# A change to a kernel

A Trainium2 kernel in raw Bass. Each change is traced through the code before it is run; then its result is given, and at the end why.

## The inputs

From the reference program:

~~~python
D_MODEL = 1024
BATCH = 1
SEQ = 1024
DEPTH = 2
SSM_WIDTH = D_MODEL // 2
SSM_GROUP = 16
SSM_GROUPS = SSM_WIDTH // SSM_GROUP
SSM_STATE = 64
DT_MIN = 1e-3
DT_MAX = 1e-1
N_HEADS = 8
QK_NOPE = 64
QK_ROPE = 32
QK_DIM = QK_NOPE + QK_ROPE
V_DIM = 64
Q_LORA = 256
KV_LORA = 128
ROPE_BASE = 10000.0
Q_BLOCK = 128
D_FF = -(-8 * D_MODEL // (3 * 256)) * 256
N_MOD = 6
EPS = 1e-6
IN_SIZES = (SSM_WIDTH, Q_LORA, KV_LORA, QK_ROPE, D_MODEL, D_MODEL)
IN_COLS = SSM_WIDTH + Q_LORA + KV_LORA + QK_ROPE + 2 * D_MODEL
kernel_name = "hybrid_s5_mla_adaln_trunk"
~~~

The reference program's inputs, by name, type and shape:

~~~text
x: float32 [1, 1024, 1024]
c: float32 [1, 1024]
positions: int32 [1, 1024]
w_ada: float32 [2, 1024, 6144]
b_ada: float32 [2, 6144]
norm1_g: float32 [2, 1024]
w_in: float32 [2, 1024, 2976]
ssm_a_re: float32 [2, 32, 64]
ssm_a_im: float32 [2, 32, 64]
ssm_log_dt: float32 [2, 32]
ssm_b_re: float32 [2, 32, 64, 16]
ssm_b_im: float32 [2, 32, 64, 16]
ssm_c_re: float32 [2, 32, 16, 64]
ssm_c_im: float32 [2, 32, 16, 64]
ssm_d: float32 [2, 512]
w_glu: float32 [2, 512, 512]
b_glu: float32 [2, 512]
w_a_out: float32 [2, 512, 1024]
q_norm_g: float32 [2, 256]
w_uq: float32 [2, 256, 768]
kv_norm_g: float32 [2, 128]
w_uk: float32 [2, 128, 512]
w_uv: float32 [2, 128, 512]
w_b_out: float32 [2, 512, 1024]
w_out: float32 [2, 1024, 1024]
norm2_g: float32 [2, 1024]
w_gate: float32 [2, 1024, 2816]
w_up: float32 [2, 1024, 2816]
w_down: float32 [2, 2816, 1024]
final_g: float32 [1024]
~~~

## The kernel

This version passes the check below. Parts that the changes do not touch are left out, as marked.

~~~python
from contextlib import ExitStack
import math
import numpy as np
import concourse.bass as bass
from concourse import mybir
from concourse.alu_op_type import AluOpType as ALU
ACT = mybir.ActivationFunctionType
F32 = mybir.dt.float32
F32R = mybir.dt.float32r
BF16 = mybir.dt.bfloat16
I32 = mybir.dt.int32
P = 128
# ... lines 13 to 27 left out
    def __init__(self, sem, per_layer, before=0):
        self.sem, self.per_layer, self.before = sem, per_layer, before
    def at(self, l, n):
        return l * self.per_layer + (n + self.before)
# ... lines 32 to 48 left out
def column_rows(c, b_ada, norm1_g, norm2_g, b_glu, q_norm_g, kv_norm_g, final_g):
    rows = np.zeros((P, b_ada.shape[0], ROWS), np.float32)
# ... lines 51 to 67 left out
def trunk(nc, x, c, positions, pos_q, row_consts, state_space, rope_const, w_ada, w_in, w_glu, w_a_out, w_uq, w_uk, w_uv,
          w_b_out, w_out, w_gate, w_up, w_down, out):
    DEPTH, _, D = w_ada.shape
    SEQ = x.shape[1]
    KT = D // P
    TT = SEQ // P
    HALF = SEQ // 2
# ... lines 75 to 85 left out
    U_U = 0
# ... lines 87 to 96 left out
    U_FFN = 50
    UNITS = U_FFN + 2
# ... lines 99 to 109 stand in the diff
    assert UNITS % 2 == 0
    xs_dram = nc.dram_tensor("xs_scratch", (P, KT, SEQ), F32, kind="Internal").ap()
# ... lines 112 to 114 left out
    mask_dram = nc.dram_tensor("mask_scratch", (P, TT, SEQ), BF16, kind="Internal").ap()
# ... lines 116 to 119 left out
    with ctx:
# ... lines 121 to 131 left out
        mean_col, eps_col, sgn, nsgn = (columns[:, j:j + 1] for j in range(4))
# ... lines 133 to 138 left out
        a1 = sb("a1", [P, KT])
        a2 = sb("a2", [P, KT])
# ... lines 141 to 175 left out
        x_sb = sb("x_sb", [P, KT, SEQ])
# ... lines 177 to 192 left out
        sq_sum = sb("sq_sum", [P, SEQ])
        place(24)
        sq_ring = sb("sq_ring", [P, 4, HALF])
# ... lines 196 to 198 left out
        rb = sb("rb", [P, SEQ])
# ... lines 200 to 306 left out
        half = sb("half", [P, SEQ])
# ... lines 308 to 312 left out
        ps = ctx.enter_context(nc.psum_tensor("ps", [P, 8, 512], F32))
# ... lines 314 to 316 left out
        def count(name, per_layer, before=0, credit=0):
            counter = Count(ctx.enter_context(nc.semaphore(name)), per_layer, before + credit)
            if credit:
                credits.append((counter, credit))
            return counter
# ... lines 322 to 341 left out
        sq_ready = [count("sq0_ready", 2 * KT), count("sq1_ready", 2 * KT)]
        sq_added = [count("sq0_added", 2 * (KT - 1)), count("sq1_added", 2 * (KT - 1))]
        sq_mm = count("sq_mm", 4)
# ... lines 345 to 351 stand in the diff
        out_half = count("out_half", 2)
        pcol_ready = count("pcol_ready", 1)
# ... lines 354 to 437 left out
        slot_used = [count("slot0_used", 2 * LAST + 1), count("slot1_used", 2 * LAST),
# ... lines 439 to 442 left out
        e_hi = count("e_hi", 16)
        e1_ready = count("e1_ready", 4)
        e_ready = count("e_ready", 12)
# ... lines 446 to 453 left out
        fin_t = count("fin_t", 0)
        out_done = count("out_done", 0)
        def wait(eng, counter, l, n):
            if counter.at(l, n) > 0:
                eng.wait_ge(counter.sem, counter.at(l, n))
# ... lines 459 to 475 left out
        PLAIN = [(lambda t: t, lambda t: t)]
# ... lines 477 to 486 left out
        def block_number(f, name):
            if f == 1:
                return PLAIN_BLOCKS.index(name)
            return 9 * (f - 1) - 3 + (LAST_BLOCKS if f == LAST else BLOCKS).index(name)
        def block_slot(f, name):
# ... lines 492 to 498 stand in the diff
        def block_view(tile, s, j=None):
            view = tile[:, s // 2, (s % 2) * HALF:(s % 2 + 1) * HALF]
            return view if j is None else view[:, j * P:(j + 1) * P]
        def block_hi_part(act, l, f, name, i=0):
            s, r = block_slot(f, name), RAW_SLOT[name]
            if name in SUMS:
                act.wait_ge(block_sum.sem, block_sum.at(l, 4 * (f - 2) + SUMS.index(name) + 1) + 8 * i)
            else:
                act.wait_ge(blocks_loaded[r].sem, blocks_loaded[r].at(l, 16 * f) + 32 * i)
            if f == 1 and name in ("A12", "A22"):
                act.wait_ge(unit_used.sem, unit_used.at(l, U_FFN + 1 + (name == "A22")))
            else:
                act.wait_ge(slot_used[s].sem, slot_used[s].at(l, block_free(f, name)) + SLOT_STEP[s] * i)
            act.activation(block_view(whi, s), blocks[:, r, :], ACT.Copy).then_inc(block_hi.sem, 1)
        def block_lo_part(pool, l, f, name, i=0):
            s, r = block_slot(f, name), RAW_SLOT[name]
            pool.wait_ge(block_hi.sem, block_hi.at(l, block_number(f, name) + 1) + 18 * i)
            pool.tensor_tensor(block_view(wlo, s), blocks[:, r, :], block_view(whi, s).bitcast(F32), ALU.subtract)\
                .then_inc(block_lo.sem, 1)
        def tail_hi_part(act, l, name):
            r, j = RAW_SLOT[name], TAIL_PLACE[name]
            act.wait_ge(blocks_loaded[r].sem, blocks_loaded[r].at(l, 16 * (LAST + name.endswith("END"))))
            act.wait_ge(slot_used[1].sem, slot_used[1].at(l, 2 * LAST - 1))
            act.activation(e1_hi[:, j, :], blocks[:, r, :], ACT.Copy).then_inc(block_hi.sem, 1)
        def tail_lo_part(pool, l, name):
            r, j = RAW_SLOT[name], TAIL_PLACE[name]
            pool.wait_ge(block_hi.sem, block_hi.at(l, block_number(LAST, name) + 1))
            pool.wait_ge(slot_used[0].sem, slot_used[0].at(l, 2 * LAST + 1))
            pool.tensor_tensor(e3_hi[:, j, :], blocks[:, r, :], e1_hi[:, j, :].bitcast(F32), ALU.subtract)\
                .then_inc(block_lo.sem, 1)
        def split_hi(act, l, n, q=0, pieces=PLAIN):
            s = n % 2
            act.wait_ge(raw_loaded[s].sem, raw_loaded[s].at(l, 32 * (n // 2 + 1)) + 32 * q)
            if l and n == 0:
                act.wait_ge(slot_used[1].sem, slot_used[1].at(l - 1, 2 * LAST))
            elif l and n == 1:
                act.wait_ge(slot_used[2].sem, slot_used[2].at(l - 1, 3 * LAST + 1))
# ... lines 536 to 540 left out
        def split_lo(pool, l, n, q=0, pieces=PLAIN):
            s = n % 2
            pool.wait_ge(w_hi_done.sem, w_hi_done.at(l, n + 1) + 2 * q)
            for dst, src in pieces:
                last = pool.tensor_tensor(dst(wlo[:, s, :]), src(raw[:, s, :]), dst(whi[:, s, :].bitcast(F32)),
                                          ALU.subtract)
            last.then_inc(w_lo_done.sem, 1)
# ... lines 548 to 566 left out
        STEPS = 2 * TT * PAIRS
        U_ORDER = ((2, 0), (2, 1), (0, 0), (0, 1), (1, 0), (1, 1), (3, 0), (3, 1))
        U_BANK = ((2, 3), (4, 5), (0, 1), (7, 6))
# ... lines 570 to 575 stand in the diff
            if o == 3:
                return t_late[:, (k + 4) % 8, :]
            return t_ring[:, h_number(o, k) % 4, :]
# ... lines 579 to 599 left out
        def half_cols(t):
            return slice(t * HALF, (t + 1) * HALF)
        def tile_products(pe, s, bank, hi, lo, kts, n_cols=P, col=0, first=True, last=True):
# ... lines 603 to 605 left out
            for wk, xk in kts:
                end = products(pe, [ps[:, bank, :], ps[:, bank + 1, :]], view_h[:, wk, col:col + P],
# ... lines 608 to 883 left out
        def _(pool):
# ... lines 885 to 888 left out
            def add_squares(l, occ, t, k):
                wait(pool, sq_ready[t], l, KT * occ + k + 1)
                if k == 1:
                    wait(pool, sq_mm, l, 2 * occ + t - 1)
                else:
                    wait(pool, sq_added[t], l, (KT - 1) * occ + k - 1)
                total = sq_sum[:, half_cols(t)]
                pool.tensor_tensor(total, sq_ring[:, 2 * t, :] if k == 1 else total, sq_ring[:, 2 * t + k % 2, :],
                                   ALU.add).then_inc(sq_added[t].sem, 1)
            for l in range(DEPTH):
# ... lines 899 to 951 left out
                def head_norm(i, head):
                    rows, n = slice(64 * head, 64 * head + 64), 2 * i + head
# ... lines 954 to 956 left out
                def head_lo(i, head):
                    rows, n = slice(64 * head, 64 * head + 64), 2 * i + head
# ... lines 959 to 1008 left out
                for n in range(KT - 2):
                    split_lo(pool, l, U_OUT + n + 2)
                    if n:
                        for t in range(2):
                            add_squares(l, 1, t, n)
                add_squares(l, 1, 0, KT - 2)
                add_squares(l, 1, 0, KT - 1)
                split_lo(pool, l, U_FFN)
# ... lines 1017 to 1023 stand in the diff
                    pool.tensor_tensor(lo, value, hi.bitcast(F32), ALU.subtract).then_inc(e_ready.sem, 1)
                def unit_lows(f, i=0):
                    for name in BLOCKS[4:]:
                        block_lo_part(pool, l, f, name, i)
                    for name in BLOCKS[:3 if f == LAST - 1 else 4]:
# ... lines 1029 to 1047 stand in the diff
                    for f in (2, 3):
                        unit_lows(f, i)
                unit_lows(LAST - 1)
                for name in LAST_BLOCKS[3:]:
                    if name in TAIL_PLACE:
                        tail_lo_part(pool, l, name)
                    else:
# ... lines 1055 to 1064 stand in the diff
            def mean_squares(l, o):
                occ, half = divmod(o, 2)
                wait(pe, sq_added[half], l, (KT - 1) * (occ + 1))
                for t in range(4 * half, 4 * half + 4):
                    last = pe.matmul(ps[:, 6, t:t + 1], sq_sum[:, t * P:(t + 1) * P], mean_col[:, :],
                                     start=True, stop=True)
                last.then_inc(sq_mm.sem, 1)
            def norm_scale(l, o):
# ... lines 1073 to 1079 stand in the diff
            for half in range(2):
                if half:
                    wait(pe, std_ready, 0, 1)
                for k in range(KT):
                    pe.wait_ge(sq_ready[half].sem, k + 1)
                    for t in range(4):
# ... lines 1086 to 1088 left out
                        if t == 2 and k == KT - 1:
                            last.then_inc(sq_added[half].sem, 1)
                    if k == KT - 1:
                        last.then_inc(sq_mm.sem, 1)
                    elif k:
                        last.then_inc(sq_added[half].sem, 1)
                    if half and k == 3:
                        norm_scale(0, 0)
            for l in range(DEPTH):
# ... lines 1098 to 1111 left out
                for k in range(U_FIRST):
                    wait(pe, h_ready, l, h_number(0, k) + 1)
                    u_products(k, [(ct, 0) for ct in U_TILES])
# ... lines 1115 to 1120 stand in the diff
                    last = u_products(k, [(ct, 1) for ct in U_TILES])
                    if k % 2:
# ... lines 1123 to 1161 left out
                def s5_part(h):
                    b, part = divmod(h - S5_LAG[l], 4)
                    if 0 <= b < 8 and part != 2:
                        (batch_transposes, batch_states, None, batch_outputs)[part](b)
                def half_unit(u, b, half):
                    end = tile_products(pe, u % 2, b, h_hi, h_lo, [(k, k) for k in range(4 * half, 4 * half + 4)],
# ... lines 1168 to 1184 left out
                def latent_squares(side):
                    wait(pe, lat_sq_ready, l, 1 + 2 * side)
                    tiles = LATENTS[side]
                    for a in tiles:
                        for t in range(TT):
                            last = pe.matmul(ps[:, 2 * side, t:t + 1], lat_sq[:, LAT_SQ[a], t * P:(t + 1) * P], mean_col[:, :],
                                             start=(a == tiles[0] and t == 0), stop=(a == tiles[-1]),
                                             skip_group_check=True)
# ... lines 1193 to 1315 left out
                for a in range(2):
                    unit_ready(pe, l, U_GLU + a)
                    for kts in (Y_ORDER[:2], Y_ORDER[2:]) if a == 0 else (Y_ORDER,):
                        if a == 0:
                            wait(pe, y_ready, l, 2 if kts[0] == 0 else 4)
                        for nn in range(2):
                            if 2 * a + nn == 3:
                                wait(pe, o_sum, l, 4 * PAIRS)
                            for k in kts:
                                end = glu_products(a, nn, k)
                            if kts[-1] == Y_ORDER[-1]:
                                end[1].then_inc((glu_mm, unit_used)[nn].sem, 1)
                for t in range(KT):
# ... lines 1329 to 1337 left out
                    for k in range(4):
                        if t == 0:
                            wait(pe, yg_ready, l, k + 1)
                        end = tile_products(pe, j, 4 * j, yg_hi, yg_lo, [(k, k)], first=(k == 0), last=(k == 3))
                    end[1].then_inc(unit_used.sem, 1)
                for n in range(KT - 2):
                    unit_ready(pe, l, U_OUT + n)
                    wait(pe, wo_ev, l, n - 1)
                    for k in range(KT):
                        if n == 0:
                            wait(pe, mg_ready, l, KT if k == KT - 1 else KT - 1)
                        end = tile_products(pe, n % 2, 2 * (n % 2), mg_hi, mg_lo, [(k, k)],
# ... lines 1350 to 1376 left out
                def block_product(f, name, i, banks):
# ... lines 1378 to 1380 left out
                    for j, (x_h, x_l) in enumerate(FACTORS[name]):
# ... lines 1382 to 1384 left out
                        end = pe.matmul(bank, w_l, x_h, start=False, stop=(j == 3), skip_group_check=added)
                    end.then_inc(slot_used[s].sem, 1)
                def down_tiles(f, i, banks, tiles):
                    side = (f - 1) % 2
                    for d in tiles:
# ... lines 1390 to 1397 left out
                        end = products(pe, [ps[:, b, :], ps[:, b + 1, :]], block_view(whi, s, d % 4),
# ... lines 1399 to 1401 left out
                        end[1].then_inc((slot_used[s] if d % 4 == 3 else dn_mm).sem, 1)
                def ffn_unit(f, i=0):
                    up_banks, down_banks = 4 * (f % 2), 4 - 4 * (f % 2)
                    pe.wait_ge(dn_ev.sem, dn_ev.at(l, KT * (f - 2) + 7) + 2 * KT * i)
                    block_product(f, "A11", i, up_banks)
# ... lines 1407 to 1409 left out
                    block_product(f, "S1", i, up_banks)
                    pe.wait_ge(p1_copied.sem, p1_copied.at(l, f - 1) + 2 * i)
# ... lines 1412 to 1422 stand in the diff
                        wait(pe, e_ready, l, 12)
                    pe.wait_ge(c_sum.sem, c_sum.at(l, 5 * (f - 2) + 2) + 10 * i)
                    block_product(f, "A22", i, up_banks)
                    down_tiles(f, i, down_banks, (6, 7))
                    pe.wait_ge(c_sum.sem, c_sum.at(l, 5 * (f - 2) + 3) + 10 * i)
                    block_product(f, "S4", i, up_banks)
                def plain_part(name, t):
                    if t == 0:
                        block_ready(1, name, 0)
                    s, k = PLAIN_SLOT[name], 4 * (name in ("A12", "A22"))
                    bank = ps[:, 4 + t + 2 * (name in ("A21", "A22")), :]
                    for j in range(4):
                        w_h, w_l, cols_ = block_view(whi, s, j), block_view(wlo, s, j), half_cols(t)
                        pe.matmul(bank, w_h, h_hi[:, k + j, cols_], start=k + j == 0, stop=False)
                        pe.matmul(bank, w_h, h_lo[:, k + j, cols_], start=False, stop=False)
                        end = pe.matmul(bank, w_l, h_hi[:, k + j, cols_], start=False, stop=k + j == KT - 1)
# ... lines 1439 to 1453 stand in the diff
                    plain_part("A22", 1)
                def tail_products(half, d, part):
                    j, hid = TAIL_PLACE[f"DN{d // 4}" + ("", "_END")[part]], 1 - LAST % 2 if part == 0 else LAST % 2
                    cols_ = slice((d % 4) * P, (d % 4 + 1) * P)
                    end = products(pe, [ps[:, TAIL_BANK[half][d], :]], e1_hi[:, j, cols_], e3_hi[:, j, cols_],
                                   [(hid_hi[hid][:, half_cols(half)], hid_lo[hid][:, half_cols(half)])],
                                   part == 0, part == 1)[0]
                    if part:
# ... lines 1462 to 1467 stand in the diff
                    block_product(LAST, "A11", 0, 4)
                    pe.wait_ge(dn_ev.sem, dn_ev.at(l, KT * (LAST - 1)))
                    block_product(LAST, "S1", 0, 4)
                    pe.wait_ge(p1_copied.sem, p1_copied.at(l, LAST - 1))
                    block_product(LAST, "A12", 0, 4)
# ... lines 1473 to 1490 left out
                    for d in (4, 5):
                        tail_products(0, d, 1)
                    for d in (6, 7):
                        bank_evicted(d - 6)
                        for part in range(2):
# ... lines 1496 to 1502 stand in the diff
                            bank_evicted(before)
# ... lines 1504 to 1518 stand in the diff
                            unit_ready(pe, l, U_FFN + w_i)
                        wait(pe, h_ready, l, KT * (2 + t) + k + 1)
                        last = tile_half(pe, w_i, 2 * w_i + t, t, h_hi, h_lo, k, k == 0, k == KT - 1)
                        if t and k == 3:
                            last.then_inc(slot_used[2 * w_i].sem, 1)
# ... lines 1524 to 1544 left out
                with pe.Fori(0, (LAST - 3) // 2) as i:
                    for f in (2, 3):
# ... lines 1547 to 1561 stand in the diff
            def copy(dst, src):
                return act.activation(dst, src, ACT.Copy)
# ... lines 1564 to 1568 left out
            def square(l, occ, t, k, tile=None):
                wait(act, sq_added[t], l, (KT - 1) * occ + (max(k - 2, 1) if k >= 2 else 0))
                act.activation(sq_ring[:, 2 * t + k % 2, :], x_sb[:, k if tile is None else tile, half_cols(t)], ACT.Square)\
                    .then_inc(sq_ready[t].sem, 1)
            def norm_std(l, o):
                t = 4 * (o % 2)
                wait(act, sq_mm, l, o + 1)
                act.activation(std[:, 0, t:t + 4], ps[:, 6, t:t + 4], ACT.Sqrt, bias=eps_col[:, :])\
# ... lines 1577 to 1583 stand in the diff
                act.activation(h_hi[:, k, half_cols(o % 2)], t_tile(o, k), ACT.Identity,
                               bias=mod[:, 3 * (o // 2), k:k + 1]).then_inc(h_hi_done.sem, 1)
# ... lines 1586 to 1593 left out
            act.activation(ang_k[:, :], half[:, :], ACT.Sin).then_inc(act_const.sem, 1)
# ... lines 1595 to 1612 left out
            for l in range(DEPTH):
                act.dma_start(xs_dram, x_sb[:, :, :]).then_inc(x_spilled.sem, 16)
# ... lines 1615 to 1669 left out
                def s5_part(h):
                    b, part = divmod(h - S5_LAG[l], 4)
# ... lines 1672 to 1751 left out
                def head_hi(i, head):
                    rows = slice(64 * head, 64 * head + 64)
# ... lines 1754 to 1838 left out
                for part, tiles in enumerate((slice(0, 2), slice(2, KT))):
                    act.dma_start(x_sb[:, tiles, :], xs_dram[:, tiles, :]).then_inc(x_back[part].sem, 16)
                for n in range(KT - 2):
                    split_hi(act, l, U_OUT + n + 2)
                    wait(act, wo_ev, l, n + 1)
                    if n == 0:
                        for part in x_back:
                            wait(act, part, l, 16)
# ... lines 1847 to 1850 left out
                    square(l, 1, 0, n)
# ... lines 1852 to 1858 stand in the diff
                    hidden_hi(l, 2, k)
# ... lines 1860 to 1862 left out
                for k in range(3, 6):
                    hidden_hi(l, 2, k)
# ... lines 1865 to 1871 stand in the diff
                        wait(act, e1_sum, l, j + 1)
# ... lines 1873 to 1881 stand in the diff
                def first_silu(t):
                    if t == 0:
                        wait(act, unit_used, l, U_FFN + 1)
                        wait(act, t_ready, l, 4 * KT)
# ... lines 1886 to 1892 stand in the diff
                    act.wait_ge(hid_mul.sem, hid_mul.at(l, 2 * f + t + 1) + 4 * i)
                    if t == 0 and f >= 2:
                        act.wait_ge(slot_used[3].sem, slot_used[3].at(l, 2 * f - 2) + 4 * i)
                    elif t == 0 and f == 1:
                        wait(act, e_ready, l, 12)
                    copy(hid_hi[f % 2][:, half_cols(t)], s_half[:, t, :]).then_inc(hid_hi_done.sem, 1)
                def gate_silu(f, i, up_banks):
                    act.wait_ge(slot_used[2].sem, slot_used[2].at(l, 3 * f - 1) + 6 * i)
# ... lines 1901 to 1905 left out
                def p1_copy(f, i, up_banks):
                    act.wait_ge(slot_used[0].sem, slot_used[0].at(l, 2 * f) + 4 * i)
                    act.wait_ge(c_sum.sem, c_sum.at(l, 5 * (f - 2)) + 10 * i)
                    copy(c_part[:, 0, :], ps[:, up_banks, :]).then_inc(p1_copied.sem, 1)
# ... lines 1910 to 1932 left out
                block_hi_part(act, l, 1, "A22")
                for j in range(4):
                    e_hi_part(1, j)
# ... lines 1936 to 1952 stand in the diff
                hid_hi_part(1, 1)
                block_hi_part(act, l, 2, "DN0")
# ... lines 1955 to 1958 left out
                ffn_unit(LAST - 1)
# ... lines 1960 to 1998 stand in the diff
                return dve.tensor_tensor(out, value, hi.bitcast(F32), ALU.subtract)
            dve.memset(mean_col[:, :], 1.0 / D).then_inc(dve_const.sem, 1)
            dve.memset(eps_col[:, :], EPS).then_inc(dve_const.sem, 1)
            for rows, v in ((slice(0, 64), -1.0), (slice(64, P), 1.0)):
                dve.memset(sgn[rows, :], v).then_inc(dve_const.sem, 1)
                dve.memset(nsgn[rows, :], -v).then_inc(dve_const.sem, 1)
# ... lines 2005 to 2009 left out
            def ada_product(l, n, m, rows=ada_raw, factors=c_bc):
# ... lines 2011 to 2013 left out
                row_products(mod[:, m, k:k + 1], rows[:, k % 2, :], factors[:, :]).then_inc(ada_used.sem, 1)
# ... lines 2015 to 2061 left out
            for n in range(2 * KT):
# ... lines 2063 to 2067 left out
                if n == 10:
                    dve.wait_ge(std_ready.sem, 1)
# ... lines 2070 to 2072 left out
                if n in (12, 14):
                    t = n // 2 - 6
                    wait(dve, w_hi_done, 0, U_U + t + 1)
# ... lines 2076 to 2083 left out
            def weight_lo(l, n):
                s = n % 2
                wait(dve, w_hi_done, l, n + 1)
                wait(dve, w_lo_done, l, n)
                apart(dve)
                lo_of(wlo[:, s, :], raw[:, s, :], whi[:, s, :]).then_inc(w_lo_done.sem, 1)
            def norm_inverse(l, o):
                t = 4 * (o % 2)
                wait(dve, std_ready, l, o + 1)
# ... lines 2093 to 2103 stand in the diff
                if o < 2 and n + 1 < 2 * KT:
                    hidden_scaled(l, *H_ORDER[n + 1])
                elif o >= 2 and k + 1 < KT:
                    hidden_scaled(l, o, k + 1)
                wait(dve, h_hi_done, l, n + 1)
                dve.scalar_tensor_tensor(h_lo[:, k, cols_], t_tile(o, k), mod[:, 3 * (o // 2), k:k + 1],
                                         h_hi[:, k, cols_].bitcast(F32), ALU.add, ALU.subtract).then_inc(h_ready.sem, 1)
# ... lines 2111 to 2115 left out
            for l in range(DEPTH):
# ... lines 2117 to 2419 left out
                                dve.wait_ge(block_lo.sem, block_lo.at(l, block_number(f - 1, "S1") + 1) + 18 * i)
# ... lines 2421 to 2425 left out
                                dve.wait_ge(block_lo.sem, block_lo.at(l, block_number(f - 1, "S4") + 1) + 18 * i)
# ... lines 2427 to 2433 left out
                            dve.wait_ge(block_lo.sem, block_lo.at(l, block_number(f, "S2") + 1) + 18 * i)
# ... lines 2435 to 2476 left out
                def hid_lo_part(f, t, i=0):
                    dve.wait_ge(hid_hi_done.sem, hid_hi_done.at(l, 2 * f + t + 1) + 4 * i)
                    lo_of(hid_lo[f % 2][:, half_cols(t)], s_half[:, t, :], hid_hi[f % 2][:, half_cols(t)])\
                        .then_inc(hid_ready.sem, 1)
                def down_part(f, banks, tiles, i=0):
                    for d in tiles:
                        if d % 4 < 3:
# ... lines 2484 to 2490 stand in the diff
                        dve.scalar_tensor_tensor(x_sb[:, d, :], pair(banks + 2 * (d % 2)), mod[:, 5, d:d + 1], x_sb[:, d, :],
                                                 ALU.mult, ALU.add).then_inc(dn_ev.sem, 1)
# ... lines 2493 to 2495 left out
                def sum_b(f, i, up_banks):
                    dve.wait_ge(slot_used[2].sem, slot_used[2].at(l, 3 * f) + 6 * i)
                    dve.tensor_tensor(t1, t1, ps[:, up_banks + 1, :], ALU.add).then_inc(c_sum.sem, 1)
                def sum_c_d(f, i, up_banks):
                    dve.wait_ge(slot_used[0].sem, slot_used[0].at(l, 2 * f + 1) + 4 * i)
# ... lines 2501 to 2504 left out
                def up_first(f, i, up_banks):
                    dve.wait_ge(slot_used[1].sem, slot_used[1].at(l, 2 * f) + 4 * i)
# ... lines 2507 to 2509 left out
                def gate_second(f, i, up_banks):
                    dve.wait_ge(slot_used[2].sem, slot_used[2].at(l, 3 * f + 1) + 6 * i)
# ... lines 2512 to 2554 left out
                wait(dve, slot_used[3], l, 2)
# ... lines 2556 to 2562 left out
                def last_down(t, k):
                    n, d = 8 * t + k, k
                    if t and k % 4 == 3:
                        wait(dve, tail_used, l, k // 4 + 1)
                    else:
                        wait(dve, dn_mm, l, 6 * (LAST - 1) + n + 1 - (n > 11))
                    if t == 0:
                        wait(dve, dn_ev, l, KT * (LAST - 2) + d + 1)
                    x_tile = x_sb[:, d, half_cols(t)]
                    dve.scalar_tensor_tensor(x_tile, ps[:, TAIL_BANK[t][k], :], mod[:, 5, d:d + 1], x_tile, ALU.mult, ALU.add)\
                        .then_inc(dn_ev.sem, 1)
                block_sums(LAST, ("S4",))
                dve.wait_ge(slot_used[0].sem, slot_used[0].at(l, 2 * LAST + 1))
# ... lines 2576 to 2578 left out
                dve.wait_ge(slot_used[2].sem, slot_used[2].at(l, 3 * LAST))
# ... lines 2580 to 2585 left out
                for k in range(KT):
                    last_down(0, k)
# ... lines 2588 to 2620 stand in the diff
def kernel(**inputs):
# ... lines 2622 to 2642 left out
    result = run_bass_kernel_spmd(nc, [arrays], core_ids=[0]).results[0]["out"]
    return np.ascontiguousarray(token_order(result).T)[None]
~~~

## The check

Each version is built for the chip and then run in the instruction-level simulator with its race detector on. The run must end, and the outputs must be finite and agree with the reference within bounds. A version can fail by a data race, a semaphore race, a deadlock, NaN or inf, wrong values, a read of memory that it has not written, or a refusal by the build. The simulator fills memory that was never written with NaN and refuses most reads of bytes that still belong to an earlier tile.

## Change 1, to the kernel above

~~~diff
--- before.py
+++ after.py
@@ -99,11 +99,11 @@
     LAST = FT - 1
     BLOCKS = ("A11", "S1", "A12", "DN0", "S3", "A22", "S2", "S4", "DN1")
     PLAIN_BLOCKS = ("A11", "A21", "A12", "A22", "DN0", "DN1")
-    LAST_BLOCKS = ("A11", "S1", "A12", "S3", "A22", "DN0", "S2", "DN0_END", "DN1", "S4", "DN1_END")
+    LAST_BLOCKS = ("A11", "S1", "A12", "S3", "A22", "S2", "DN0", "DN1", "S4", "DN0_END", "DN1_END")
     W_SLOT = {"A11": 0, "S3": 0, "S1": 1, "A22": 1, "A12": 2, "S2": 2, "S4": 2, "DN0": 3, "DN1": 3}
-    PLAIN_SLOT = {"A11": 0, "A12": 1, "A21": 2, "A22": 3, "DN0": 0, "DN1": 1}
+    PLAIN_SLOT = {"A11": 0, "A12": 1, "A21": 2, "A22": 3, "DN0": 0, "DN1": 2}
     TAIL_PLACE = {"DN0": 0, "DN1": 1, "DN0_END": 2, "DN1_END": 3}
-    TAIL_BANK = ((0, 1, 2, 3, 4, 5, 0, 1), (2, 3, 5, 7, 0, 1, 2, 3))
+    TAIL_BANK = ((0, 1, 2, 3, 4, 5, 0, 1), (2, 3, 4, 7, 0, 1, 2, 3))
     RAW_SLOT = {"A11": 0, "A12": 1, "A21": 2, "S3": 2, "A22": 3, "S1": 4, "S2": 5, "S4": 5, "DN0": 6, "DN1": 7,
                 "DN0_END": 6, "DN1_END": 0}
     SUMS = ("S1", "S3", "S2", "S4")
@@ -345,7 +345,7 @@
         std_ready = count("std_ready", 4)
         rstd_ready = count("rstd_ready", 4)
         rb_mm = count("rb_mm", 4)
-        rb_ready = count("rb_ready", 4)
+        rb_ready = count("rb_ready", 2)
         t_ready = count("t_ready", 4 * KT)
         h_hi_done = count("h_hi_done", 4 * KT)
         h_ready = count("h_ready", 4 * KT)
@@ -492,7 +492,7 @@
             return (PLAIN_SLOT if f == 1 else W_SLOT)[name]
         def block_free(f, name):
             if f == 1:
-                return {"A11": 1, "A21": 1, "DN0": 2, "DN1": 1}[name]
+                return {"A11": 1, "A21": 1, "DN0": 2, "DN1": 3}[name]
             return {"A11": 2 * f - 1, "S1": 2 * f - 2, "A12": 3 * f - 2, "DN0": 2 * f - 2, "S3": 2 * f, "A22": 2 * f - 1,
                     "S2": 3 * f - 1, "DN1": 2 * f - 1, "S4": 3 * f}[name]
         SLOT_STEP = (4, 4, 6, 4)
@@ -570,6 +570,8 @@
         U_TILES = (1, 3, 2, 0)
         U_FIRST = 4
         H_ORDER = [(0, k) for k in range(5)] + [(1, k) for k in range(5)] + [(t, k) for k in range(5, KT) for t in range(2)]
+        def rb_bank(l, o):
+            return (5, 4 if l == DEPTH else 5, 4, 5)[o]
         def t_tile(o, k):
             if o == 2:
                 return t_low[:, k, :] if k < 4 else t_up[:, k - 4, :]
@@ -1017,7 +1019,7 @@
                 add_squares(l, 1, 1, KT - 2)
                 add_squares(l, 1, 1, KT - 1)
                 def e_lo_part(m, j):
-                    wait(pool, e_hi, l, 4 * (m - 1) + j + 1)
+                    wait(pool, e_hi, l, 3 * j + m + 3)
                     value, hi, lo = ((t_late[:, j, :], e2_hi[:, j, :], e2_lo[:, j, :]),
                                      (t_late[:, 4 + j, :], e3_hi[:, j, :], e3_lo[:, j, :]),
                                      (t_low[:, j, :], h_hi[:, j, half_cols(1)], h_lo[:, j, half_cols(1)]))[m - 2]
@@ -1029,19 +1031,12 @@
                         block_lo_part(pool, l, f + 1, name, i)
                 for name in PLAIN_BLOCKS[:5]:
                     block_lo_part(pool, l, 1, name)
-                for j in range(3):
-                    e_lo_part(2, j)
-                block_lo_part(pool, l, 1, "DN1")
-                e_lo_part(2, 3)
                 for j in range(4):
-                    e_lo_part(3, j)
-                block_lo_part(pool, l, 2, "A11")
-                for j in range(2):
-                    e_lo_part(4, j)
-                block_lo_part(pool, l, 2, "S1")
-                for j in range(2, 4):
-                    e_lo_part(4, j)
-                for name in ("A12", "DN0"):
+                    for m in (2, 3, 4):
+                        e_lo_part(m, j)
+                    if j == 0:
+                        block_lo_part(pool, l, 1, "DN1")
+                for name in BLOCKS[:4]:
                     block_lo_part(pool, l, 2, name)
                 apart(pool)
                 with pool.Fori(0, (LAST - 3) // 2) as i:
@@ -1055,10 +1050,9 @@
                         block_lo_part(pool, l, LAST, name)
                 for k in range(1, KT):
                     add_squares(l + 1, 0, 0, k)
-                for k in range(1, KT if l + 1 < DEPTH else KT - 1):
-                    if k == 4 and l + 1 < DEPTH:
-                        split_lo(pool, l + 1, U_U)
-                    add_squares(l + 1, 0, 1, k)
+                if l + 1 < DEPTH:
+                    for k in range(1, KT):
+                        add_squares(l + 1, 0, 1, k)
         @block.tensor
         def _(pe):
             pe.wait_ge(pool_const.sem, 2)
@@ -1073,7 +1067,7 @@
                 half = o % 2
                 wait(pe, rstd_ready, l, o + 1)
                 for t in range(4):
-                    last = pe.matmul(ps[:, 4 + half, t * P:(t + 1) * P],
+                    last = pe.matmul(ps[:, rb_bank(l, o), t * P:(t + 1) * P],
                                      rstd[:, 0, 4 * half + t:4 * half + t + 1].broadcast_to([P, P]), ident[:, 0:P],
                                      start=True, stop=True)
                 last.then_inc(rb_mm.sem, 1)
@@ -1115,6 +1109,7 @@
                     if k == 1 and l:
                         mean_squares(l, 1)
                     if k == 2:
+                        wait(pe, rb_ready, l, 1)
                         norm_scale(l, 1)
                 for k in range(U_FIRST):
                     wait(pe, h_ready, l, h_number(1, k) + 1)
@@ -1412,11 +1407,11 @@
                     block_product(f, "A12", i, up_banks)
                     down_tiles(f, i, down_banks, (0, 1))
                     if f == 2:
-                        wait(pe, e_ready, l, 4)
+                        wait(pe, e_ready, l, 10)
                     block_product(f, "S2", i, up_banks)
                     down_tiles(f, i, down_banks, (2, 3))
                     if f == 2:
-                        wait(pe, e_ready, l, 8)
+                        wait(pe, e_ready, l, 11)
                     block_product(f, "S3", i, up_banks)
                     down_tiles(f, i, down_banks, (4, 5))
                     if f == 2:
@@ -1439,15 +1434,15 @@
                     if name == "A22":
                         end.then_inc(slot_used[3].sem, 1)
                     elif t:
-                        end.then_inc(slot_used[s].sem, 3 if name == "A21" else 1)
+                        end.then_inc(slot_used[s].sem, 1 if name == "A11" else 2)
                 def plain_unit():
-                    for name in ("A11", "A12"):
+                    for name in ("A11", "A21"):
                         for t in range(2):
                             plain_part(name, t)
                     down_tiles(1, 0, 0, (0, 1))
-                    plain_part("A21", 0)
+                    plain_part("A12", 0)
                     down_tiles(1, 0, 0, (2, 3))
-                    plain_part("A21", 1)
+                    plain_part("A12", 1)
                     down_tiles(1, 0, 0, (4, 5))
                     plain_part("A22", 0)
                     down_tiles(1, 0, 0, (6, 7))
@@ -1462,6 +1457,19 @@
                         end.then_inc((tail_used if half and d % 4 == 3 else dn_mm).sem, 1)
                 def bank_evicted(n):
                     pe.wait_ge(dn_ev.sem, dn_ev.at(l, KT * (LAST - 1) + n + 1))
+                def final_square(k):
+                    if k == 0:
+                        wait(pe, std_ready, DEPTH, 1)
+                    wait(pe, sq_ready[1], DEPTH, k + 1)
+                    for t in range(4):
+                        last = pe.matmul(ps[:, 6, 4 + t:5 + t], sq_ring[:, 2 + k % 2, t * P:(t + 1) * P], mean_col[:, :],
+                                         start=(k == 0 and t == 0), stop=(k == KT - 1), skip_group_check=True)
+                        if t == 2 and k == KT - 1:
+                            last.then_inc(sq_added[1].sem, 1)
+                    if k == KT - 1:
+                        last.then_inc(sq_mm.sem, 1)
+                    elif k:
+                        last.then_inc(sq_added[1].sem, 1)
                 def last_unit():
                     sums = 5 * (LAST - 2)
                     pe.wait_ge(dn_ev.sem, dn_ev.at(l, KT * (LAST - 2) + 7))
@@ -1496,7 +1504,7 @@
                             tail_products(0, d, part)
                     pe.wait_ge(c_sum.sem, c_sum.at(l, sums + 2))
                     block_product(LAST, "S4", 0, 4)
-                    for d, before in enumerate((2, 3, 5, None, 6, 7)):
+                    for d, before in enumerate((2, 3, 4, None, 6, 7)):
                         if before is None:
                             pe.wait_ge(c_sum.sem, c_sum.at(l, sums + 6))
                         else:
@@ -1504,15 +1512,16 @@
                         tail_products(1, d, 0)
                     mean_squares(l + 1, 0)
                     pe.wait_ge(hid_ready.sem, hid_ready.at(l, 2 * LAST + 2))
-                    for d in range(3):
+                    for d in range(2):
                         tail_products(1, d, 1)
                     norm_scale(l + 1, 0)
-                    for d in range(3, 6):
+                    for d in range(2, KT):
+                        if d > 5:
+                            bank_evicted(d + 2)
+                            tail_products(1, d, 0)
                         tail_products(1, d, 1)
-                    for d in (6, 7):
-                        bank_evicted(d + 2)
-                        for part in range(2):
-                            tail_products(1, d, part)
+                        if d > 2 and l + 1 == DEPTH:
+                            final_square(d - 3)
                 def first_up(w_i, t, ks):
                     for k in ks:
                         if k == 0 and t == 0:
@@ -1547,15 +1556,9 @@
                         ffn_unit(f, i)
                 ffn_unit(LAST - 1)
                 last_unit()
-            wait(pe, sq_added[1], DEPTH, KT - 2)
-            for part in range(2):
-                if part:
-                    wait(pe, sq_ready[1], DEPTH, KT)
-                for t in range(4, TT):
-                    rows = (sq_sum[:, t * P:(t + 1) * P], sq_ring[:, 2 + (KT - 1) % 2, (t - 4) * P:(t - 3) * P])[part]
-                    last = pe.matmul(ps[:, 6, t:t + 1], rows, mean_col[:, :], start=(part == 0 and t == 4),
-                                     stop=(part == 1), skip_group_check=True)
-            last.then_inc(sq_mm.sem, 1)
+                if l + 1 == DEPTH:
+                    for k in range(5, KT):
+                        final_square(k)
             norm_scale(DEPTH, 1)
         @block.scalar
         def _(act):
@@ -1577,7 +1580,7 @@
                     .then_inc(std_ready.sem, 1)
             def norm_rows(l, o):
                 wait(act, rb_mm, l, o + 1)
-                copy(rb[:, half_cols(o % 2)], ps[:, 4 + o % 2, :]).then_inc(rb_ready.sem, 1)
+                copy(rb[:, half_cols(o)], ps[:, rb_bank(l, o), :]).then_inc(rb_ready.sem, 1)
             def hidden_hi(l, o, k):
                 n = h_number(o, k)
                 wait(act, t_ready, l, n + 1)
@@ -1852,7 +1855,6 @@
                 table(ACT.Sqrt)
                 norm_std(l, 2)
                 split_hi(act, l, U_FFN)
-                norm_rows(l, 2)
                 wait(act, wo_ev, l, KT + 1)
                 square(l, 1, 1, KT - 2)
                 for k in range(3):
@@ -1865,7 +1867,6 @@
                 norm_std(l, 3)
                 for k in range(6, KT):
                     hidden_hi(l, 2, k)
-                norm_rows(l, 3)
                 table(ACT.Silu)
                 def e_hi_part(m, j):
                     if m == 1:
@@ -1873,9 +1874,9 @@
                     elif m == 2:
                         wait(act, e_sum, l, 3 * j + 3)
                     elif m == 3:
-                        wait(act, e_ready, l, j + 1)
+                        wait(act, e_ready, l, 3 * j + 1)
                     elif j == 0:
-                        wait(act, slot_used[2], l, 4)
+                        wait(act, slot_used[2], l, 3)
                     value, hi = ((t_low[:, j, :], e1_hi[:, j, :]), (t_late[:, j, :], e2_hi[:, j, :]),
                                  (t_late[:, 4 + j, :], e3_hi[:, j, :]), (t_low[:, j, :], h_hi[:, j, half_cols(1)]))[m - 1]
                     copy(hi, value).then_inc(e_hi.sem, 1)
@@ -1886,7 +1887,7 @@
                     act.activation(s_half[:, t, :], ps[:, t, :], ACT.Silu).then_inc(silu_done.sem, 1)
                 def plain_silu(t):
                     if t == 0:
-                        wait(act, slot_used[1], l, 1)
+                        wait(act, slot_used[1], l, 2)
                     wait(act, hid_ready, l, t + 1)
                     act.activation(s_half[:, t, :], ps[:, 4 + t, :], ACT.Silu).then_inc(silu_done.sem, 1)
                 def hid_hi_part(f, t, i=0):
@@ -1936,17 +1937,14 @@
                 for t in range(2):
                     hid_hi_part(0, t)
                 block_hi_part(act, l, 1, "DN0")
-                for j in range(3):
-                    e_hi_part(2, j)
-                block_hi_part(act, l, 1, "DN1")
-                e_hi_part(2, 3)
                 for j in range(4):
-                    e_hi_part(3, j)
+                    for m in (2, 3, 4):
+                        e_hi_part(m, j)
+                    if j == 0:
+                        block_hi_part(act, l, 1, "DN1")
                 for t in range(2):
                     plain_silu(t)
                 block_hi_part(act, l, 2, "A11")
-                for j in range(4):
-                    e_hi_part(4, j)
                 block_hi_part(act, l, 2, "S1")
                 hid_hi_part(1, 0)
                 block_hi_part(act, l, 2, "A12")
@@ -1960,39 +1958,41 @@
                 p1_copy(LAST, 0, 4)
                 for name in ("S3", "A22"):
                     block_hi_part(act, l, LAST, name)
-                tail_hi_part(act, l, "DN0")
                 block_hi_part(act, l, LAST, "S2")
                 gate_silu(LAST, 0, 4)
-                for name in ("DN0_END", "DN1"):
+                for name in ("DN0", "DN1"):
                     tail_hi_part(act, l, name)
                 block_hi_part(act, l, LAST, "S4")
-                tail_hi_part(act, l, "DN1_END")
+                for name in ("DN0_END", "DN1_END"):
+                    tail_hi_part(act, l, name)
                 hid_hi_part(LAST, 0)
                 def last_square(t, k):
                     wait(act, dn_ev, l, KT * (LAST - 1 + t) + k + 1)
                     square(l + 1, 0, t, k)
-                for k in range(6):
+                for k in range(KT - 1):
                     last_square(0, k)
                 second_silu(LAST, 0)
-                last_square(0, 6)
                 hid_hi_part(LAST, 1)
-                last_square(0, 7)
+                last_square(0, KT - 1)
                 table(ACT.Sqrt)
                 norm_std(l + 1, 0)
-                for k in range(4):
-                    last_square(1, k)
                 if l + 1 < DEPTH:
+                    last_square(1, 0)
+                    norm_rows(l + 1, 0)
                     split_hi(act, l + 1, U_U)
-                last_square(1, 4)
-                norm_rows(l + 1, 0)
-                for k in range(3):
-                    if l + 1 < DEPTH:
+                    last_square(1, 1)
+                    for k in range(2):
                         hidden_hi(l + 1, 0, k)
-                    last_square(1, 5 + k)
-                if l + 1 < DEPTH:
+                        last_square(1, 2 + k)
+                    last_square(1, 4)
+                    hidden_hi(l + 1, 0, 2)
+                    for k in range(5, KT):
+                        last_square(1, k)
                     split_hi(act, l + 1, U_U + 1)
+                else:
+                    for k in range(KT):
+                        last_square(1, k)
             norm_std(DEPTH, 1)
-            norm_rows(DEPTH, 1)
         @block.vector
         def _(dve):
             def lo_of(out, value, hi):
@@ -2093,11 +2093,14 @@
                 dve.reciprocal(rstd[:, 0, t:t + 4], std[:, 0, t:t + 4]).then_inc(rstd_ready.sem, 1)
             def hidden_scaled(l, o, k):
                 cols_, n = half_cols(o % 2), h_number(o, k)
-                if k == 0:
+                row = ps[:, rb_bank(l, o), :] if o >= 2 else rb[:, cols_]
+                if o < 2 and k == 0:
                     wait(dve, rb_ready, l, o + 1)
+                elif k == 0:
+                    wait(dve, rb_mm, l, o + 1)
                 if o < 2:
                     wait(dve, h_ready, l, n - 3)
-                dve.scalar_tensor_tensor(t_tile(o, k), x_sb[:, k, cols_], (a1, a2)[o // 2][:, k:k + 1], rb[:, cols_],
+                dve.scalar_tensor_tensor(t_tile(o, k), x_sb[:, k, cols_], (a1, a2)[o // 2][:, k:k + 1], row,
                                          ALU.mult, ALU.mult).then_inc(t_ready.sem, 1)
             def hidden_lo(l, o, k):
                 cols_, n = half_cols(o % 2), h_number(o, k)
@@ -2484,7 +2487,7 @@
                             dve.wait_ge(dn_mm.sem, dn_mm.at(l, 6 * (f - 1) + d - d // 4 + 1) + 12 * i)
                         elif f == 1:
                             s = PLAIN_SLOT["DN1" if d == 7 else "DN0"]
-                            dve.wait_ge(slot_used[s].sem, slot_used[s].at(l, 3 - s))
+                            dve.wait_ge(slot_used[s].sem, slot_used[s].at(l, 3 + s // 2))
                         else:
                             dve.wait_ge(slot_used[3].sem, slot_used[3].at(l, 2 * (f - 1) + d // 4 + 1) + 4 * i)
                         dve.wait_ge(dn_ev.sem, dn_ev.at(l, KT * (f - 2) + d + 1) + 2 * KT * i)
@@ -2588,33 +2591,36 @@
                 gate_second(LAST, 0, 4)
                 hid_product(LAST, 1, t3)
                 hid_lo_part(LAST, 1)
+                norm_inverse(l + 1, 0)
                 for k in range(2):
                     last_down(1, k)
-                norm_inverse(l + 1, 0)
-                for k in range(2, 4):
-                    last_down(1, k)
-                last_down(1, 4)
                 if l + 1 < DEPTH:
                     wait(dve, a1_ready, l + 1, 0)
                     hidden_scaled(l + 1, 0, 0)
-                last_down(1, 5)
-                if l + 1 < DEPTH:
+                    for k in (2, 3):
+                        last_down(1, k)
                     hidden_lo(l + 1, 0, 0)
-                last_down(1, 6)
-                if l + 1 < DEPTH:
+                    weight_lo(l + 1, U_U)
+                    last_down(1, 4)
                     hidden_lo(l + 1, 0, 1)
-                last_down(1, 7)
+                    for k in (5, 6, 7):
+                        last_down(1, k)
             def result(t, k):
                 cols_ = half_cols(t)
                 dve.scalar_tensor_tensor(fin[:, k, cols_], x_sb[:, k, cols_], cols[:, 0, ROW_FG + k:ROW_FG + k + 1],
-                                         rb[:, cols_], ALU.mult, ALU.mult).then_inc(fin_t.sem, 1)
-            wait(dve, rb_ready, DEPTH, 1)
-            for k in range(5):
+                                         ps[:, rb_bank(DEPTH, t), :], ALU.mult, ALU.mult).then_inc(fin_t.sem, 1)
+            for k in range(2, 6):
+                last_down(1, k)
+            wait(dve, rb_mm, DEPTH, 1)
+            for k in (6, 7):
+                result(0, k - 6)
+                last_down(1, k)
+            for k in range(2, 6):
                 result(0, k)
             norm_inverse(DEPTH, 1)
-            for k in range(5, KT):
+            for k in range(6, KT):
                 result(0, k)
-            wait(dve, rb_ready, DEPTH, 2)
+            wait(dve, rb_mm, DEPTH, 2)
             for k in range(KT):
                 result(1, k)
 WEIGHTS = ("w_ada", "w_in", "w_glu", "w_a_out", "w_uq", "w_uk", "w_uv", "w_b_out", "w_out", "w_gate", "w_up", "w_down")
~~~

### Trace

1. Hunks, in order.
- LAST_BLOCKS reordered; plain DN1 moves from weight slot 1 to 2; TAIL_BANK[1][2] goes from 5 to 4.
- rb_ready per layer 4 to 2.
- block_free(1,"DN1") 1 to 3.
- New rb_bank: banks 5, 5 (4 at l=DEPTH), 4, 5.
- e_lo_part waits e_hi at 3j+m+3; Pool order becomes j-major.
- Pool drops split_lo(l+1,U_U) and the final add_squares of half 1.
- norm_scale writes rb_bank; PE waits rb_ready 1 before norm_scale(l,1).
- e_ready waits 10, 11.
- plain_part increments; A21 and A12 swap.
- final_square: bank 6, sq_ring, sq_added[1], sq_mm; tail reordered.
- ACT: norm_rows only for o<2; e_hi, plain_silu waits; tail order.
- DVE: hidden_scaled and result read PSUM; down_part wait; weight_lo(l+1,U_U); tail order.

2. rb_ready. The remaining norm_rows are (l,0) and (l,1), two per layer, matching `count("rb_ready", 2)`. In layer l≥1, at(l,1)=2l+1 is the increment of norm_rows(l,0), which frees bank 5 before norm_scale(l,1) rewrites it. The calls for layer 0 and for norm_rows(l,1) are left out.

3. e counters. ACT: four m=1 copies, then (j,m) is number 4+3j+(m-2)+1 = 3j+m+3, as Pool waits. e_ready order (j,m) gives 3j+m-1: last m=2 is 10, last m=3 is 11, last m=4 is 12; the PE waits 10, 11, 12 agree. e_hi_part(3,j) waits 3j+1, the e_lo of (2,j), produced after e_hi(2,j), earlier on ACT. No cycle there.

4. Plain slot counts. Slot 2: free at 1 (block_free A21), A21 now adds 2, giving 3; DN1 down tile 7 adds 1, giving 4, and f=2 A12 needs 3·2-2=4. Slot 1: A12 adds 2, giving 2; S1 of f=2 needs 2·2-2=2; before it was 1+1. Totals are unchanged. `3 + s // 2`: DN0 (s=0) 3, DN1 (s=2) 4, both the down-tile increments. plain_silu waits slot 1 at 2, the single jump after A12 t=1, which finishes banks 4 and 5.

5. Does e_hi_part(4,0) overwrite h_hi too early? It writes h_hi[:, 0..3, half 1] after slot 2 reaches 3. A11 and A21 read k=0..3, and A21 t=1 is the last; matmuls complete in program order, by the Trainium skill's "PSUM — Partial Sum Buffer". A12 and A22 read k=4..7. It also reads t_low, as e1 does; the DVE writer of that is left out.

6. Cycle in the plain unit? ACT order: DN0 hi, e(2,0), e(3,0), e(4,0), DN1 hi. DN0 hi needs slot 0 at 2 (A11 t=1). e(4,0) and DN1 hi need A21 t=1, which precedes every down tile on PE. DN1 lo on Pool follows e_lo(·,0). down_tiles (4,5) then proceeds. Block numbers for ACT and Pool still run A22 (4), DN0 (5), DN1 (6), then A11, S1, A12, DN0 of f=2. Bank groups: A21 opens banks 6,7 with `start=k + j == 0`, A22 closes them. A21 now writes 6,7 directly after A11; norm_std(l,3) read bank 6 before h of half 1 could exist, which first_up waited on. What else read bank 7 or 6 earlier is left out.

7. Last blocks. ACT order after A12: S3, A22, S2, DN0, DN1, S4, DN0_END, DN1_END, equal to the new LAST_BLOCKS; Pool iterates the tuple. tail_hi waits slot 1 at 2·LAST-1 (S1 product); tail_lo waits slot 0 at 2·LAST+1 (S3 product). Earlier DN0 lo stood before S2 lo; now S2 comes first, which relaxes it. S4 lo precedes DN0_END lo: S4 hi needs slot 2 at 3·LAST (S2 product) and the S4 sum, which DVE issues before its tail work. Tail part 1 needs the END blocks only after that; none of these depend on tail products in the printed lines. The raw load order for slots 6, 0, 7 is left out; DN0 hi still precedes DN0_END hi.

8. Banks 4 and 5 read by DVE in the second norm. hidden_scaled(l,2,k) reads bank 4 and (l,3,k) bank 5, after rb_mm at k=0, in queue order after. One PSUM tensor input only; a2 column is a pointer scalar, legal. Who writes bank 4 next? plain_part A11, after first_up waited h_ready for all k of both halves; h_ready(k) follows h_hi_done, which follows t_ready(k). first_up uses banks 0 to 3. Whether the last W_out tiles use bank 4 or 5 is left out (lines 1350 to 1376); the old code also wrote 4 and 5 by norm_scale there, but released them after one ACT copy, so a later W_out write to bank 4 would now be exposed. It cannot be settled from printed lines.

9. Tail banks. Half 0: 0,1,2,3,4,5,0,1; half 1: 2,3,4,7,0,1,2,3 with evictions 2,3,4,c_sum,6,7, each the half-0 tile in that bank. norm_scale(l+1,0) writes bank 5, last read by last_down(0,5). PE passed bank_evicted(7), a dn_ev count from DVE covering tile 5. Bank 5 may also be read by gate_second; PE waited c_sum sums+6 and hid_ready 2·LAST+2, and rstd_ready comes from norm_inverse, after gate_second on DVE. d=6,7 wait evictions 8, 9, last_down(1,0) and (1,1), banks 2 and 3.

10. Tail cycle, l+1<DEPTH. DVE norm_inverse needs norm_std, needing mean_squares, which precedes the hid_ready wait on PE. ACT: last_square(1,0) needs last_down(1,0), after norm_inverse, needing tail d=0, before norm_scale. norm_rows follows norm_scale. split_hi(l+1,0) waits slot 1 at 2·LAST, long past. DVE hidden_lo(0) needs hidden_hi(0), after last_square(1,1): available. weight_lo needs split_hi, done. hidden_lo(1) needs hidden_hi(1), after last_square(1,2), done. The weight_lo wait on w_lo_done at(l+1,0) orders the count. last_square(1,5..7) follow last_down 5..7; PE d=6,7 need only evictions 8, 9.

11. Final layer. final_square(d-3) for d=3..7 gives k=0..4, then 5..7. sq_added[1] increments: k=1..6 and one at k=7, seven in all. square k waits max(k-2,1): k=2 waits 1 (k=1 done, so k=0 too), k=3 waits 1, k=7 waits 5. Each frees ring slot 2+k%2. final_square(0) after d=3 needs last_down(1,0); final_square(k) needs last_down(1,k), from tail d=k<k+3. DVE: last_down 2..5, rb_mm, result, last_down 6 needs tail d=6, after final_square(2): satisfied. Bank 6: start at k=0,t=0 clears bits; t=1..3 overwrite, later k accumulate; std_ready 1 orders it after norm_std's read. Start flags on other banks do not touch bank 6.

12. norm_scale(DEPTH,1) writes bank 4, last read by last_down(1,2), before norm_inverse(DEPTH,1) on DVE. Bank 5 keeps being read by result(0,6..7) while PE writes bank 4; no clash. ACT reads no bank 5 in this layer.

13. Forecast. Counts agree, no cycle appears, and every printed bank reuse is ordered. The riskiest new access is the long DVE read of banks 4 and 5 in hidden_scaled, closed against A11 by `wait(pe, h_ready, l, KT * (2 + t) + k + 1)`. A pass is expected; a race through left-out lines is the remaining risk.

Verdict before the run: it passes the check (chance of passing: 66 in 100).

### Result

The version passed the check. It also gave the right result on a Trainium2 chip.

## Why change 1 passed

A near version failed with a data race:

~~~text
PsumBankConflict: PSUM bank conflict (core 0): DVE READ(ps) and the earlier Activation READ(ps) both use PSUM bank 5, partitions 0-31, and nothing orders them: the earlier instruction is Activation instruction #22 and engine DVE is only synchronized with Activation instructions through #19.
Prior Instruction I-13994 : ACT Activation wait:S[rb_mm]>=1 out=[dt.float32@rb_93_set:[[1024, 128], [1, 512]]] in=[dt.float32@ps_set+2560:[[4096, 128], [1, 512]], 0, 1, 0] func=ActivationFunctionType.Copy  update:S[rb_ready]++1
[cut]
~~~

From that version to this one:

~~~diff
--- before.py
+++ after.py
@@ -2094,6 +2094,6 @@
             def hidden_scaled(l, o, k):
                 cols_, n = half_cols(o % 2), h_number(o, k)
-                row = ps[:, rb_bank(l, o), :] if o >= 2 or (o, k) == (0, 0) else rb[:, cols_]
-                if (o, k) in ((0, 1), (1, 0)):
+                row = ps[:, rb_bank(l, o), :] if o >= 2 else rb[:, cols_]
+                if o < 2 and k == 0:
                     wait(dve, rb_ready, l, o + 1)
                 elif k == 0:
~~~

The most exposed place is the norm row in PSUM, where ACT and DVE can both be released by `rb_mm`. The deciding rule is in the Trainium skill's "PSUM — Partial Sum Buffer": two engines on one bank and quadrant collide, reads against reads included. The message agrees.

This version gives each row one PSUM reader. For o<2, ACT's `norm_rows` copies bank 5, and DVE reads `rb[:, cols_]` after `if o < 2 and k == 0: wait(dve, rb_ready, l, o + 1)`. For o≥2 and in `result`, DVE reads `ps[:, rb_bank(...), :]`, and the matching `norm_rows` calls are removed.

The near version added `or (o, k) == (0, 0)` and moved the first `rb_ready` wait to (0, 1). `hidden_scaled(l, 0, 0)` then read `rb_bank(l, 0)` = 5 after waiting only on `rb_mm`, while `norm_rows(l, 0)` read that bank on the same count.

I-13994 is that copy: it waits `rb_mm>=1`, reads offset 2560 = 5·512, writes `rb` and increments `rb_ready`. A count of 1 means l=0, o=0. The DVE instruction is not printed; it is likely `hidden_scaled(0, 0, 0)`. By the skill page such a collision raises status 1004 and can return wrong data; the near version was not run on the chip, as far as shown.

The trace in hindsight. The forecast was right. Steps 2 and 8 decided it: `norm_rows` remains only for o<2, and in `hidden_scaled` DVE reads the norm row from PSUM only for o≥2. The trace tested those reads against PE writers; only step 12 touched an ACT read against a DVE read, the risk the near version shows.

Step 12, "ACT reads no bank 5 in this layer", is false for the final layer: `plain_silu(1)` reads `ps[:, 4 + t, :]` = bank 5. It holds only for the final norm.

Steps 2, 5, 6, 7 and 8 rested on left-out lines. The pass settles those doubts for the simulator: the layer-0 calls, the writer of `t_low`, other users of banks 6 and 7, raw load order, and W_out on banks 4 and 5.

To carry over. When a change makes DVE read a PSUM bank directly instead of ACT's SBUF copy, check for each index that the ACT copy of that bank is removed or ordered by a semaphore. Two readers of one bank released by the same matmul count can collide.
